# A change to a kernel

A Trainium2 kernel in raw Bass. Each change is traced through the code before it is run; then its result is given, and at the end why.

## The inputs

From the reference program:

~~~python
D_MODEL = 1024
BATCH = 1
SEQ = 128
DEPTH = 2
DEC_BATCH = 1
DEC_SEQ = 512
PAST_LEN = 128
GRID_W = 64
N_AB_LAYERS = (DEPTH + 1) // 2
N_CD_LAYERS = DEPTH // 2
MIX_WIDTH = D_MODEL
HEAD_DIM = 64
ROPE_THETA = 10000.0
RMS_EPS = 1e-6
Q_BLOCK = 128
CONV_W = 4
CONV_LEFT = 2
CONV_RIGHT = CONV_W - 1 - CONV_LEFT
LRU_WIDTH = MIX_WIDTH // 2
LRU_BLOCKS = 8
LRU_BW = LRU_WIDTH // LRU_BLOCKS
LRU_C = 8.0
DIFF_HEADS = (MIX_WIDTH // 2) // (2 * HEAD_DIM)
DIFF_QK = DIFF_HEADS * 2 * HEAD_DIM
DIFF_V = DIFF_HEADS * 2 * HEAD_DIM
IN_AB = 2 * LRU_WIDTH + 2 * DIFF_QK + DIFF_V
DELTA_HEADS = 4
DELTA_DK = (MIX_WIDTH // 2) // DELTA_HEADS
DELTA_DV = DELTA_DK
DELTA_WIDTH = DELTA_HEADS * DELTA_DV
DELTA_CONV_CH = 2 * DELTA_HEADS * DELTA_DK + DELTA_WIDTH
DELTA_CHUNK = 64
GQA_HEADS = (MIX_WIDTH // 2) // HEAD_DIM
GQA_KV_HEADS = 2
GQA_GROUP = GQA_HEADS // GQA_KV_HEADS
GQA_WIDTH = GQA_HEADS * HEAD_DIM
N_EXPERTS = 16
EC_CAPACITY_FACTOR = 2
EXPERT_FF = D_MODEL // 2
~~~

The reference program's inputs, by name, type and shape:

~~~text
x_prompt: float32 [1, 128, 1024]
x_sample: float32 [1, 512, 1024]
state_lru: float32 [1, 1, 2, 512]
cache_diff_k: float32 [1, 1, 128, 4, 2, 64]
cache_diff_v: float32 [1, 1, 128, 4, 128]
state_delta: float32 [1, 1, 2, 4, 128, 128]
cache_gqa_k: float32 [1, 1, 128, 2, 64]
cache_gqa_v: float32 [1, 1, 128, 2, 64]
c: float32 [1, 1024]
c_ctx: float32 [1024]
norm1_g: float32 [2, 1024]
norm2_g: float32 [2, 1024]
w_mod: float32 [2, 1024, 6144]
b_mod: float32 [2, 6144]
w_in_ab: float32 [1, 1024, 2560]
lru_conv_w: float32 [1, 4, 512]
lru_conv_b: float32 [1, 512]
lru_wa: float32 [1, 2, 8, 64, 64]
lru_ba: float32 [1, 2, 512]
lru_wi: float32 [1, 2, 8, 64, 64]
lru_bi: float32 [1, 2, 512]
lru_lam: float32 [1, 2, 512]
diff_q_gain: float32 [1, 64]
diff_k_gain: float32 [1, 64]
diff_lam: float32 [1, 4, 64]
diff_sub_gain: float32 [1, 128]
w_in_cd: float32 [1, 1024, 2832]
delta_conv_w: float32 [1, 4, 1536]
delta_a_log: float32 [1, 2, 4]
delta_dt_bias: float32 [1, 2, 4]
delta_norm_g: float32 [1, 128]
gqa_q_gain: float32 [1, 64]
gqa_k_gain: float32 [1, 64]
w_out: float32 [2, 1024, 1024]
router_w: float32 [2, 1024, 16]
exp_w1: float32 [2, 16, 1024, 512]
exp_w3: float32 [2, 16, 1024, 512]
exp_w2: float32 [2, 16, 512, 1024]
~~~

## The kernel

This version passes the check below. Parts that the changes do not touch are left out, as marked.

~~~python
from contextlib import ExitStack
import concourse.bass as bass
from concourse import mybir
F32 = mybir.dt.float32
U32 = mybir.dt.uint32
ACT = mybir.ActivationFunctionType
ALU = mybir.AluOpType
AX_X = mybir.AxisListType.X
P = 128
D = 1024
KD = D // P
NS, NP = 512, 128
T = NS + NP
NT = T // P
ST = NS // P
HD = 64
PADW = NS + NP + 6
PS0, PP0 = 2, NS + 5
UW = PADW - 3
UP0 = NS + 3
NE, CAPS, CAPP = 16, 64, 16
CAP = CAPS + CAPP
FF = 512
FT = FF // P
# ... lines 25 to 28 left out
WHOLE = ("ident", "ones", "cum0", "cum1", "block")
BLOCKS = ["ident", "neg0", "neg1"] + [f"level{e}{s}" for e in range(2) for s in range(6)]
# ... lines 31 to 35 left out
    def add(self, name, pair=None):
# ... lines 37 to 49 left out
def build(nc, io, outs):
    with ExitStack() as ctx:
# ... lines 52 to 54 left out
        def S(name):
            if name not in sems:
                sems[name] = ctx.enter_context(nc.semaphore("s_" + name))
            return sems[name]
# ... lines 59 to 80 left out
        strips = sb("strips", [P, NE])
        sm = sb("sm", [P, 640])
        AR = 23480
        arena = sb("arena", [P, AR])
        C = {n: cst[:, i, :] for i, n in enumerate(WHOLE)}
        C64 = {n: cst64[:, i, :] for i, n in enumerate(BLOCKS)}
        ident, ones = C["ident"], C["ones"]
        def ar(off, *shape):
            n = 1
            for x in shape:
                n *= x
            assert off + n <= AR, (off, n)
            v = arena[:, off:off + n]
            if len(shape) == 2:
                v = v.rearrange("p (a b) -> p a b", b=shape[1])
            elif len(shape) == 3:
                v = v.rearrange("p (a b c) -> p a b c", b=shape[1], c=shape[2])
            return v
# ... lines 99 to 106 left out
        hs = sm[:, 0:8]
        nlam = sm[:, 8:9]
        hba, hbi = sm[:, 16:24], sm[:, 24:32]
        spt = sm[:, 32:112]
        stl = sm[:, 112:120]
        smx = sm[:, 120:160]
# ... lines 113 to 116 left out
        ssq = sm[:, 160:200]
        sps = sm[:, 200:208]
        anl = sm[:, 208:216]
# ... lines 120 to 130 left out
        def filled(eng, name):
            pair, n = units.of[name]
            eng.wait_ge(pair_full[pair], n)
            return PSUM[:, pair, :]
        def release(ins, name):
            ins.then_inc(pair_free[units.of[name][0]], 1)
        def emptied(eng, name):
            pair, n = units.of[name]
            eng.wait_ge(pair_free[pair], n)
# ... lines 140 to 175 left out
        for l in range(2):
# ... lines 177 to 183 left out
            for s in range(6):
                slot_uses[s] += NE // 2
# ... lines 186 to 222 left out
        def setup_late_dma(act):
# ... lines 224 to 237 left out
            for l in range(2):
                act.dma_start(wr[:, l, :, 0:NE], io["router_w"][l].rearrange("(k p) e -> p k e", p=P)).then_inc(q, 16)
        wg = ar(10000, 16, P).rearrange("p (q c) m -> p q c m", c=4)
        def setup_gates_dma(act):
            q = S("late_here")
            for r in range(2):
                for i, w in enumerate(("lru_wa", "lru_wi")):
                    for half in range(2):
                        src = io[w][0, r].rearrange("(t h) c d -> h c t d", h=2)[half]
                        act.dma_start(wg[64 * half:64 * half + 64, 2 * r + i, :, 64 * half:64 * half + 64],
                                      src).then_inc(q, 16)
        LATE_ALL = 16 * (19 + 8)
        def setup_pe(pe):
            pe.wait_ge(S("cols_here"), 16 * 3)
            ps = take(pe, "cols")
            pe.transpose(ps[:, 0:P], ar(6000, 128), ident)
            finish(pe.transpose(ps[:, 512:628], ar(6200, 128)[0:116, :], ident[0:116, 0:116]), "cols")
# ... lines 255 to 257 left out
        def keep_busy(pe, ps, n):
            for _ in range(n):
                pe.matmul(ps[:, 0:512], ident, cst[:, 0:4, :].rearrange("p a b -> p (a b)"), start=True, stop=True)
        def flip_in_pe(pe, tag):
            for k in range(KD):
                ps = take(pe, (tag, k))
                for t in range(NT):
                    last = pe.transpose(ps[:, t * P:t * P + P], rows[:, t, k * P:k * P + P], ident)
                finish(last, (tag, k))
        def mark(v):
            return v.memset(smx[:, 36:37], 0.0)
        def copy(eng, dst, src):
            return eng.activation(dst, src, ACT.Copy) if eng is nc.scalar else eng.tensor_copy(dst, src)
        def flip_in_read(eng, tag, part):
            for k in range(part, KD, 2):
                release(copy(eng, xT[:, k, :], filled(eng, (tag, k))[:, 0:T]), (tag, k))
# ... lines 274 to 288 left out
        negl = sm[:, 216:224]
# ... lines 290 to 303 left out
        def setup_dve(v, step):
# ... lines 305 to 310 left out
            release(v.tensor_copy(cA[:, :], ps[:, 0:P]), "cols")
            v.tensor_reduce(strips[:, :], ident.rearrange("p (q r) -> p r q", r=32)[:, 0:NE, :], AX_X, ALU.add)
            flip_in_read(v, "x_in", 1)
        def setup_late_dve(v, step):
# ... lines 315 to 327 left out
            step(v.tensor_tensor(sps[:, 4:5], sps[:, 3:4], sps[:, 2:3], ALU.subtract))
# ... lines 329 to 332 left out
        def setup_pool(g):
            g.wait_ge(S("zeroed"), 1)
            filled(g, ("mod_rows", 3))
            for half, tiles in enumerate((slice(0, 2), slice(2, NT))):
# ... lines 337 to 340 left out
        modsum = sm[:, 616:624]
# ... lines 342 to 356 left out
        def mod_turn_pe(pe, i, pair=None):
# ... lines 358 to 360 left out
            for f in range(4):
                last = pe.transpose(ps[:, f * P:f * P + P], mrow[i % 2][:, f * P:f * P + P], ident)
            finish(last, u)
        def mod_act(act, i):
# ... lines 365 to 367 left out
            release(copy(act, mrow[i % 2], filled(act, u)[:, 0:512]), u)
# ... lines 369 to 380 left out
        def late_mod_turn(pe, i, row):
# ... lines 382 to 384 left out
            for f in range(4):
                last = pe.transpose(ps[:, f * P:f * P + P], row[:, f * P:f * P + P], ident)
# ... lines 387 to 392 left out
        def late_mod_dve(v, step, i):
            u = ("late_turn", i)
            mod_sums(v, step, i, b_filled(v, u))
            b_release(mark(v), u)
        def mod_sums(v, step, i, ps):
            _, l, m, h = all_mods[i]
            c0 = 8 * m + 4 * h
# ... lines 400 to 402 left out
            b = cA[:, 32 + 48 * l + c0:32 + 48 * l + c0 + 4].unsqueeze(2).broadcast_to((P, 4, 2))
            step(v.tensor_tensor(modt[:, l, c0:c0 + 4, :], sums, b, ALU.add))
# ... lines 405 to 410 left out
        def mod_keep_act(act, i):
            u = ("mod", i)
            ps = filled(act, u)[:, 0:512].rearrange("p (f q r) -> p f q r", q=4, r=32)[:, :, :, 0:2]
            release(act.activation(mod_raw(i), ps, ACT.Copy), u)
        def mod_kept_dve(v, step, i):
            _, l, m, h = all_mods[i]
            emptied(v, ("mod", i))
            c0 = 8 * m + 4 * h
            sums = modsum.rearrange("p (f g) -> p f g", g=2)
            step(v.tensor_reduce(sums, mod_raw(i).rearrange("p f q r -> p f r q"), AX_X, ALU.add))
            b = cA[:, 32 + 48 * l + c0:32 + 48 * l + c0 + 4].unsqueeze(2).broadcast_to((P, 4, 2))
            step(v.tensor_tensor(modt[:, l, c0:c0 + 4, :], sums, b, ALU.add))
# ... lines 423 to 427 left out
        def mod_dve(v, step, i):
            _, l, m, h = all_mods[i]
            u = ("mod", i)
            c0 = 8 * m + 4 * h
# ... lines 432 to 436 left out
            b = cA[:, 32 + 48 * l + c0:32 + 48 * l + c0 + 4].unsqueeze(2).broadcast_to((P, 4, 2))
            if i == 0:
                emptied(v, "cols")
            release(v.tensor_tensor(modt[:, l, c0:c0 + 4, :], sums, b, ALU.add), u)
# ... lines 441 to 453 left out
        seg = ((0, NS), (NS, T))
# ... lines 455 to 467 left out
        root5 = sm[:, 9:14]
        diag5 = ar(20000, T)
        def norm_spread_pe(pe, l, n):
# ... lines 471 to 473 left out
            pe.matmul(ps[:, 0:NS], ones, diag5[:, 0:NS], start=True, stop=True)
            finish(pe.matmul(ps[:, NS:T], ones, diag5[:, NS:T], start=True, stop=True), u)
        def norm_spread_act(act, l, n):
            u = ("nrb", l, n)
            release(copy(act, rstd, filled(act, u)[:, 0:T]), u)
# ... lines 479 to 501 left out
        def norm_root_act(act, l, n):
            ps = filled(act, ("nrm", l, n))
            release(act.activation(root5, ps[:, 0:NT], ACT.Sqrt, scale=1.0 / D, bias=1e-6), ("nrm", l, n))
            if (l, n) == (0, 1):
                mod_act(act, 14)
        def norm_shift_act(act, l, n):
            for k in H_ACT:
                normed(act, l, n, k)
                for g in range(2):
                    a, b = seg[g]
# ... lines 512 to 520 left out
        def norm_rstd_dve(v, step, l, n):
            emptied(v, ("nrm", l, n))
            step(v.reciprocal(root5, root5))
            v.tensor_tensor(diag5.rearrange("p (t c) -> p t c", c=P), ident.unsqueeze(1).broadcast_to((P, NT, P)),
                            root5.unsqueeze(2).broadcast_to((P, NT, P)), ALU.mult).then_inc(S("n_diag"), 1)
        def norm_scale_dve(v, l, n):
            def shifted(k):
                normed(v, l, n, k)
                for g in range(2):
                    a, b = seg[g]
# ... lines 531 to 543 left out
        def proj_T_one(pe, l, c, f):
# ... lines 545 to 549 left out
            if l == 0 and c == 0 and f == 0:
                for k in range(KD):
                    h_here(pe, l, 0, k)
                    pe.matmul(ps[:, 0:NS], lhs(k), hT[:, k, 0:NS], start=(k == 0), stop=(k == KD - 1))
                    last = pe.matmul(ps[:, NS:T], lhs(k), hT[:, k, NS:T], start=(k == 0), stop=(k == KD - 1))
                finish(last, u)
                return
            mmk(pe, ps[:, 0:NS], lhs, lambda k: hT[:, k, 0:NS])
            finish(mmk(pe, ps[:, NS:T], lhs, lambda k: hT[:, k, NS:T]), u)
# ... lines 559 to 583 left out
        def read_T_one(eng, l, c, dst, f, padded):
            u = ("pT", l, c, f)
            ps = filled(eng, u)
            if padded:
                copy(eng, dst[:, f, PS0:PS0 + NS], ps[:, 0:NS]).then_inc(S("pad_evac" + str(f % 2)), 1)
                release(copy(eng, dst[:, f, PP0:PP0 + NP], ps[:, NS:T]), u)
            else:
                release(copy(eng, dst[:, f, :], ps[:, 0:T]), u)
# ... lines 592 to 595 left out
        def read_R_one(eng, l, c, dst, tp):
# ... lines 597 to 600 left out
            release(copy(eng, dst[:, 2 * tp:2 * tp + m, :], ps.rearrange("p (a b) -> p a b", a=2)[:, 0:m, 0:n]), u)
# ... lines 602 to 609 left out
        def pads_dve(v, step, pad):
            step(v.memset(pad[:, :, 0:2], 0.0))
            step(v.memset(pad[:, :, PS0 + NS:PP0], 0.0))
            step(v.memset(pad[:, :, PADW - 1:PADW], 0.0))
        def conv_dve(v, step, out, src, w, b):
            if b is None:
                step(v.tensor_scalar(out, src[:, 0:UW], w(0), None, ALU.mult))
            else:
                step(v.tensor_scalar(out, src[:, 0:UW], w(0), b, ALU.mult, ALU.add))
            for tap in range(1, 4):
                ins = v.scalar_tensor_tensor(out=out, in0=src[:, tap:tap + UW], scalar=w(tap), in1=out,
# ... lines 621 to 624 left out
        def gates_pe(pe, i):
# ... lines 626 to 629 left out
            for q in (2 * (i % 2), 2 * (i % 2) + 1):
                u = ("gate", ct, q)
                ps = take(pe, u)
                pe.matmul(ps[:, 0:NS], wg[:, q, ct, :], uT[:, ct, 0:NS], start=True, stop=True)
                finish(pe.matmul(ps[:, NS:UW], wg[:, q, ct, :], uT[:, ct, NS:UW], start=True, stop=True), u)
        def lru_gates_act(act, step, i):
# ... lines 636 to 642 left out
            release(act.activation(tr, filled(act, ("gate", ct, 2 * d))[:, 0:UW], ACT.Tanh, scale=0.5,
                                   bias=hba[:, c8:c8 + 1]), ("gate", ct, 2 * d))
            release(act.activation(ti, filled(act, ("gate", ct, 2 * d + 1))[:, 0:UW], ACT.Tanh, scale=0.5,
# ... lines 646 to 796 left out
        def lru_scan_dve(v, step, j):
# ... lines 798 to 803 left out
            r = slice(None, None, 1 if d == 0 else -1)
            step(v.tensor_tensor_scan(h[:, 0:NS][:, r], a[:, 0:NS][:, r], ti[:, 0:NS][:, r],
# ... lines 806 to 811 left out
            if d == 1:
                step(v.tensor_tensor(uT[:, ct, 0:NS], hfb[0][:, 0:NS], hfb[1][:, 0:NS], ALU.add))
                step(v.tensor_tensor(uT[:, ct, NS:T], hfb[0][:, UP0:UW], hfb[1][:, UP0:UW], ALU.add))
        pscr = ar(19728, NT * 8, HD)
        oscr = ar(19728, 512)
        def rope_dve(v, step, x, nh, scr):
# ... lines 818 to 821 left out
            for t in range(ST):
# ... lines 823 to 828 left out
                v.tensor_tensor(x1[:, t], a, b, ALU.subtract)
# ... lines 830 to 840 left out
        def hn_act(act, src, scr, eps_scale, ss):
            hn_count[0] += 1
            k = hn_count[0]
            act.activation(scr, src, ACT.Square).then_inc(S("hn_sq"), 1)
# ... lines 845 to 864 left out
        def o_apply(v, step, x, rs, gain, gate_rows=None):
            x4 = x.rearrange("p (h d) -> p h d", d=P)
            step(v.tensor_tensor(x4, x4, rs.unsqueeze(2).broadcast_to((P, 4, P)), ALU.mult))
            ins = v.tensor_tensor(x4, x4, gain.unsqueeze(1).broadcast_to((P, 4, P)), ALU.mult)
            if gate_rows is not None:
                step(ins)
                ins = v.tensor_tensor(x, x, gate_rows, ALU.mult)
# ... lines 872 to 879 left out
        def diff_act(act, step):
            act.wait_ge(S("y_first"), 4)
            for h in range(4):
                release(copy(act, kT[:, h, :], filled(act, ("kT", h))[:, 0:768]), ("kT", h))
            def exps(i, c):
# ... lines 885 to 889 left out
                release(act.activation(pb[i % 2][:, c, 0:n], filled(act, u)[:, 0:n], ACT.Exp,
                                       bias=nmax(i, c), accum_out=psum_of(i, c)), u)
            def dy_read(t):
                u = ("dyT", t)
                release(copy(act, hT[:, 4:8, t * P:t * P + P],
                             filled(act, u)[:, 0:512].rearrange("p (h c) -> p h c", c=P)), u)
            def turned(i):
# ... lines 897 to 900 left out
                release(copy(act, aT[i % 2][:, 0:n], filled(act, u)[:, 0:n]), u)
            for i in range(len(ITS) + 4):
                if i < len(ITS):
                    exps(i, 0)
                if 0 <= i - 2 < len(ITS):
                    turned(i - 2)
# ... lines 907 to 924 left out
        def diff_rows_dve(v, step, j):
# ... lines 926 to 930 left out
            mark(v).then_inc(S(("dq_done", "cache_k_ready")[j]), 1)
            rope_dve(v, step, x[:, 0:ST], 8, ar(2584, 2048))
            if j:
                mark(v).then_inc(S("qk_rows"), 1)
        def diff_dve(v, step):
# ... lines 936 to 938 left out
            for h in range(4):
                release(v.tensor_copy(qT[:, h, :], filled(v, ("qT", h))[:, 0:T]), ("qT", h))
# ... lines 941 to 955 left out
            def rows_out(i):
                t, h = ITS[i]
                release(v.tensor_scalar(osb[:, t, h * P:h * P + P], filled(v, ("do", i))[:, 0:P], rsum(i), None,
# ... lines 959 to 981 left out
        def diff_pe(pe):
# ... lines 983 to 986 left out
            for h in range(4):
                u = ("kT", h)
                ps = take(pe, u)
                c = slice(h * P, h * P + P)
                pe.transpose(ps[:, 0:P], dk_c[:, c], ident)
                for t in range(NT):
                    last = pe.transpose(ps[:, (t + 1) * P:(t + 2) * P], kr[:, t, c], ident)
# ... lines 994 to 996 left out
                for t in range(NT):
                    last = pe.transpose(ps[:, t * P:t * P + P], qr[:, t, c], ident)
# ... lines 999 to 1025 left out
            def dy_turn(t):
# ... lines 1027 to 1029 left out
                for h in range(4):
                    last = pe.transpose(ps[:, h * P:h * P + P], osb[:, t, h * P:h * P + P], ident)
                finish(last, u)
            def turn(i):
# ... lines 1034 to 1036 left out
                for j in range(NT if ITS[i][0] < ST else 1):
                    last = pe.transpose(ps[:, j * P:j * P + P], pb[i % 2][:, 0, j * P:j * P + P], ident)
# ... lines 1039 to 1041 left out
            for i in range(len(ITS) + 3):
                if i < len(ITS):
                    scores(i, 0)
                if 0 <= i - 2 < len(ITS):
                    turn(i - 2)
                if i < 2:
                    keep_busy(pe, PSUM[:, 2, :], 3 if i == 0 else 2)
                if i < len(ITS):
                    scores(i, 1)
                if 0 <= i - 3 < len(ITS):
                    rows(i - 3)
            keep_busy(pe, bank_of(7), 3)
            for t in range(NT):
                dy_turn(t)
        def layer0_outputs(g):
            g.wait_ge(S("cache_k_ready"), 1)
            g.dma_start(outs["new_cache_diff_k"].rearrange("a b t h c d -> t (a b h c d)"), kr[:, ST, :])\
                .then_inc(S("caches"), 16)
            for tp in range(3):
                emptied(g, ("pR", 0, 4, tp))
            g.dma_start(outs["new_cache_diff_v"].rearrange("a b t h d -> t (a b h d)"), vr[:, ST, :])\
                .then_inc(S("caches"), 16)
            g.wait_ge(S("y_first"), 4)
            with nc.allow_non_contiguous_dma(reason="a small state"):
                g.dma_start(outs["new_state_lru"][0, 0].rearrange("r (c p) -> p (r c)", p=P), stl)\
                    .then_inc(S("caches"), 16)
        def out_pe(pe, l):
            if l == 0:
                pe.wait_ge(S("y_here"), 4)
                for t in range(NT):
                    emptied(pe, ("dyT", t))
            else:
                layer1_ready(pe)
            for c in range(2):
                w = arrived(pe, ("out", l, c, 0))
                for f in range(4):
                    u = ("out", l, 4 * c + f)
                    ps = take(pe, u)
                    lhs = lambda k: w[:, k, f * P:f * P + P]
                    mmk(pe, ps[:, 0:NS], lhs, lambda k: hT[:, k, 0:NS])
                    finish(mmk(pe, ps[:, NS:T], lhs, lambda k: hT[:, k, NS:T]), u)
                chunk_last["out", l, c, 0] = u
        def add_gated(v, l, m, k, ps, u):
            a, b = seg[0]
            v.scalar_tensor_tensor(out=xT[:, k, a:b], in0=ps[:, a:b], scalar=modt[:, l, 8 * m + k, 0:1],
                                   in1=xT[:, k, a:b], op0=ALU.mult, op1=ALU.add).then_inc(S("x_half"), 1)
            a, b = seg[1]
            release(v.scalar_tensor_tensor(out=xT[:, k, a:b], in0=ps[:, a:b], scalar=modt[:, l, 8 * m + k, 1:2],
                                           in1=xT[:, k, a:b], op0=ALU.mult, op1=ALU.add), u)
        def residual_dve(v, step, l, kind):
            nl, nn = (l, 1) if kind == "out" else (l + 1, 0)
            for k in range(KD):
                u = (kind, l, k)
                add_gated(v, l, 2 if kind == "out" else 5, k, filled(v, u), u)
                if k >= 2 and kind == "out":
                    norm_add(v, nl, nn, k - 1)
# ... lines 1098 to 1109 stand in the diff
        hrow = ar(12800, NT, D)
        rows_m = ar(12800, NT, D)
        xrow = ar(12800, NT, D)
        grow = ar(17920, D)
        def route_pe(pe, l):
            u = ("logit", l)
            ps = take(pe, u)
            if l == 0:
                mod_rows_pe(pe, 15)
            else:
                keep_busy(pe, ps, 2)
            for k in range(KD):
                h_here(pe, l, 1, k)
                out = ps[32 * (k % 4):32 * (k % 4) + 32, :]
                pe.matmul(out[:, 0:NS], wr[:, l, k, :], hT[:, k, 0:NS], start=(k < 4), stop=(k >= 4))
                last = pe.matmul(out[:, NS:T], wr[:, l, k, :], hT[:, k, NS:T], start=(k < 4), stop=(k >= 4))
            finish(last, u)
            for t in range(NT):
                u = ("hr", l, t)
                ps = take(pe, u)
                for k in range(KD):
                    last = pe.transpose(ps[:, k * P:k * P + P], hT[:, k, t * P:t * P + P], ident)
                finish(last, u)
                if t == 0:
                    emptied(pe, ("logit", l))
                    u = ("lrow", l)
                    ps = take(pe, u)
                    for j in range(NT):
                        last = pe.matmul(ps[:, NE * j:NE * j + NE], logits4[:, j * P:j * P + P], strips[:, :],
                                         start=True, stop=True)
                    finish(last, u)
            if l == 0:
                mod_turn_pe(pe, 14)
                mod_turn_pe(pe, 15)
                mod_rows_pe(pe, 16)
            pe.wait_ge(S("aff"), l + 1)
# ... lines 1146 to 1152 stand in the diff
                    u = ("xr", t)
                    ps = take(pe, u)
                    for k in range(KD):
                        last = pe.transpose(ps[:, k * P:k * P + P], xT[:, k, t * P:t * P + P], ident)
                    finish(last, u)
            if l == 1:
                pe.wait_ge(S("x_half"), 24)
                for k in range(4, KD):
                    emptied(pe, ("out", 1, k))
                residual_rows((0, 1, 2))
            if l == 0:
                for i in range(17, 20):
                    mod_rows_pe(pe, i)
                    mod_turn_pe(pe, i - 1)
                mod_turn_pe(pe, 19)
# ... lines 1168 to 1177 stand in the diff
        def beside_first_pe(pe, l):
            if l == 0:
                return
            for g in range(2):
                u = ("grow", g)
                ps = take(pe, u, 1 + g)
                for k in range(KD):
                    col = modt[:, 1, 40 + k, g:g + 1].broadcast_to((P, P))
                    last = pe.matmul(ps[:, k * P:k * P + P], col, ident, start=True, stop=True)
                finish(last, u)
        def beside_first_act(act, l):
            if l == 0:
                return
            for g in range(2):
                u = ("grow", g)
                r = (slice(0, CAPS), slice(CAPS, CAP))[g]
                release(copy(act, grow[r], filled(act, u)[r]), u)
        def route_act(act, step, l):
            if l == 0:
                mod_act(act, 15)
            act.activation(sps[:, 6:7], sps[:, 0:1], ACT.Exp)
            for t in range(NT):
                u = ("hr", l, t)
                release(copy(act, hrow[:, t, :], filled(act, u)), u)
                if t == 0:
                    act.wait_ge(S("lg_sub"), l + 1)
                    act.activation(lg, lg, ACT.Exp).then_inc(S("lg_exp"), 1)
            if l == 0:
                mod_keep_act(act, 14)
                mod_keep_act(act, 15)
                for i in range(16, 20):
                    mod_act(act, i)
                    if i > 16:
                        mod_keep_act(act, i - 1)
                mod_keep_act(act, 19)
            if l == 1:
                act.wait_ge(S("h_stored"), 32)
                for t in range(NT):
                    u = ("xr", t)
                    release(copy(act, xrow[:, t, :], filled(act, u)), u)
# ... lines 1218 to 1251 stand in the diff
            g.dma_start(DR["h", l].rearrange("(t p) d -> p t d", p=P), hrow).then_inc(S("h_stored"), 16)
        xe = [hflat[0:CAP, 1024 * i:1024 * i + 1024] for i in range(2)]
        ye = [hflat[0:CAP, 2048 + 1024 * i:3072 + 1024 * i] for i in range(2)]
        xeT = [ar(20000 + 640 * i, 2, 4 * CAP) for i in range(2)]
        hid = [ar(21280 + 320 * i, FT, CAP) for i in range(2)]
        slu = [hflat[:, 4096 + 320 * i:4416 + 320 * i].rearrange("p (f t) -> p f t", f=FT) for i in range(2)]
        PER = (1, 1, 2, 1)
        lin = [PSUM[:, 1, 0:FT * CAP].rearrange("p (f t) -> p f t", f=FT),
               PSUM[:, 2, :].rearrange("p (h b) -> p h b", h=2)[:, :, 0:2 * CAP].rearrange("p h (f t) -> p h f t", f=2)]
        lin_of = lambda j, f: lin[1][:, f // 2, f % 2, :] if j else lin[0][:, f, :]
        def moe_pe(pe, l):
            while units.next % 4:
                u = ("skip", l, units.next)
                take(pe, u)
                units.uses[units.of[u][0]] -= 1
            base = list(units.uses)
            moe_base[l] = base
            def take_at(pair, i, n):
                pe.wait_ge(pair_free[pair], i * PER[pair] + (base[pair] + n))
            def gather_T(i, par):
                pe.wait_ge(S(f"gathered{par}"), (i - par) * 8 + (16 + 128 * l))
                take_at(0, i, 0)
                ps = PSUM[:, 0, :]
                for k in range(KD):
                    o = 512 * (k // 4) + CAP * (k % 4)
                    last = pe.transpose(ps[:, o:o + CAP], xe[par][:, k::KD], ident[0:CAP, 0:CAP])
                last.then_inc(pair_full[0], 1)
            def expert(i, par, nxt):
                s = 3 - 3 * par
                w1, w3 = (slots[s + j].rearrange("p (k n) -> p k n", n=FF) for j in range(2))
                w2 = slots[s + 2].rearrange("p (k n) -> p k n", n=D)
                pe.wait_ge(pair_free[0], i + (base[0] + 1))
                for j, w in enumerate((w1, w3)):
                    pe.wait_ge(w_here[s + j], (i - par) * 8 + 16 * (slot_of["exp", l, s + j] + 1))
                    take_at(1 + j, i, 0)
                    for f in range(FT):
                        for k in range(KD):
                            rhs = xeT[par][:, k // 4, CAP * (k % 4):CAP * (k % 4) + CAP]
                            for c in range(0, P, 64):
                                last = pe.matmul(lin_of(j, f)[c:c + 64, :], w[:, k, f * P + c:f * P + c + 64], rhs,
                                                 start=(k == 0), stop=(k == KD - 1))
                        if f == FT - 1 or (j, f) == (1, 1):
                            last.then_inc(pair_full[1 + j], 1)
                if nxt is not None:
                    gather_T(nxt, 1 - par)
                pe.wait_ge(w_here[s + 2], (i - par) * 8 + 16 * (slot_of["exp", l, s + 2] + 1))
                take_at(3, i, 0)
                for f0, f1 in ((0, 2), (2, FT)):
                    pe.wait_ge(pair_free[2], i * 2 + (base[2] + f1 // 2))
                    for half in range(2):
                        for f in range(f0, f1):
                            last = pe.matmul(PSUM[0:CAP, 3, 512 * half:512 * half + 512], hid[par][:, f, :],
                                             w2[:, f, 512 * half:512 * half + 512], start=(f == 0), stop=(f == FT - 1))
                last.then_inc(pair_full[3], 1)
            take_at(0, 0, 0)
# ... lines 1307 to 1310 left out
            with pe.Fori(0, NE // 2 - 1) as i:
                expert(i * 2, 0, i * 2 + 1)
                expert(i * 2 + 1, 1, i * 2 + 2)
            expert(NE - 2, 0, NE - 1)
            expert(NE - 1, 1, None)
            for pair in range(4):
                units.uses[pair] = base[pair] + NE * PER[pair]
        def moe_act_run(act, l):
            base = moe_base[l]
            def xt(i, par):
                act.wait_ge(pair_full[0], i + (base[0] + 1))
                ps = PSUM[:, 0, :].rearrange("p (a b) -> p a b", a=2)[:, :, 0:4 * CAP]
                act.activation(xeT[par], ps, ACT.Copy).then_inc(pair_free[0], 1)
            def expert(i, par, nxt):
                act.wait_ge(pair_full[1], i + (base[1] + 1))
                act.activation(slu[par], lin[0], ACT.Silu).then_inc(pair_free[1], 1)
                if nxt is not None:
                    xt(nxt, 1 - par)
                if l == 1:
                    return
                act.wait_ge(pair_full[3], i + (base[3] + 1))
                act.wait_ge(S(f"y_room{par}"), (i - par) * 8 + 16)
                act.activation(ye[par][:, 0:512], PSUM[0:CAP, 3, 0:512], ACT.Copy, scale=gateT[:, bass.ds(i, 1)])\
                    .then_inc(S("y_low"), 1)
            emptied(act, ("gi", l))
            xt(0, 0)
            beside_first_act(act, l)
            with act.Fori(0, NE // 2 - 1) as i:
                expert(i * 2, 0, i * 2 + 1)
                expert(i * 2 + 1, 1, i * 2 + 2)
            expert(NE - 2, 0, NE - 1)
            expert(NE - 1, 1, None)
        def moe_dve(v, step, l):
            base = moe_base[l]
            def expert(i, par):
                v.wait_ge(pair_free[1], i + (base[1] + 1))
                for h in range(2):
                    f = slice(2 * h, 2 * h + 2)
                    v.wait_ge(pair_full[2], i * 2 + (base[2] + h + 1))
                    v.tensor_tensor(hid[par][:, f, :], slu[par][:, f, :], lin[1][:, h], ALU.mult)\
                        .then_inc(pair_free[2], 1)
                v.wait_ge(pair_full[3], i + (base[3] + 1))
                if l == 1:
                    v.wait_ge(S(f"out_room{par}"), (i - par) * 16 + 16)
                    v.scalar_tensor_tensor(out=ye[par], in0=PSUM[0:CAP, 3, :], scalar=gateT[:, bass.ds(i, 1)],
                                           in1=grow[0:CAP], op0=ALU.mult, op1=ALU.mult).then_inc(pair_free[3], 1)
                    return
                v.wait_ge(S("y_low"), i + 1)
                v.tensor_scalar(ye[par][:, 512:1024], PSUM[0:CAP, 3, 512:1024], gateT[:, bass.ds(i, 1)], None,
                                ALU.mult).then_inc(pair_free[3], 1)
            emptied(v, ("gi", l))
            if l == 0:
                for i in range(14, 20):
                    mod_kept_dve(v, step, i)
            if l == 1:
                for g in range(2):
                    emptied(v, ("grow", g))
            with v.Fori(0, NE // 2) as i:
                expert(i * 2, 0)
# ... lines 1370 to 1376 stand in the diff
                if e >= 2:
                    g.wait_ge(pair_full[0], base[0] + e - 1)
                g.indirect_dma_start(xe[e % 2], None, DR["h", l], off(e)).then_inc(S(f"gathered{e % 2}"), 16)
            for e in range(3):
                gather(e)
            if l == 1:
                for t in range(NT):
                    emptied(g, ("xr", t))
                g.dma_start(outs["y_sample"][0].rearrange("(t p) d -> p t d", p=P), xrow[:, 0:ST, :])\
                    .then_inc(S("out_room0"), 16)
                g.dma_start(outs["y_prompt"][0], xrow[:, ST, :]).then_inc(S("out_room1"), 16)
            for e in range(NE):
                if e + 3 < NE:
                    gather(e + 3)
                g.wait_ge(pair_free[3], base[3] + e + 1)
                if l == 1:
                    if e:
                        g.wait_ge(S(f"out_room{(e - 1) % 2}"), 32 * ((e - 1) // 2 + 1) + 16)
                    else:
                        g.wait_ge(S("out_room0"), 16)
                        g.wait_ge(S("out_room1"), 16)
                    room = S(f"out_room{e % 2}")
                    g.indirect_dma_start(outs["y_sample"][0], bass.IndirectOffsetOnAxis(ap=idxT[0:CAPS, e:e + 1], axis=0),
                                         ye[e % 2][0:CAPS], None, compute_op=ALU.add).then_inc(room, 16)
                    g.indirect_dma_start(outs["y_prompt"][0],
                                         bass.IndirectOffsetOnAxis(ap=idx_p[:, e:e + 1], axis=0),
                                         ye[e % 2][CAPS:CAP], None, compute_op=ALU.add).then_inc(room, 16)
                    continue
                if e:
                    g.wait_ge(S(f"y_room{(e - 1) % 2}"), 16 * ((e - 1) // 2 + 1) + 16)
                g.indirect_dma_start(DR["m"], off(e), ye[e % 2], None, compute_op=ALU.add)\
                    .then_inc(S(f"y_room{e % 2}"), 16)
        def read_by_now(sp, c):
            u = chunk_last[c]
            (b_filled if u[0] == "late" else filled)(sp, u)
        def load_stream(sp):
            for c, s, prev in loads:
                if c[0] != "experts":
                    if prev is not None:
                        if prev[0] == "experts":
                            l = prev[1]
                            sp.wait_ge(pair_full[1 + s], moe_base[l][1 + s] + NE * PER[1 + s])
                        else:
                            read_by_now(sp, prev)
                    if c == chunks[0][1]:
                        sp.wait_ge(S("x_here"), 16 * NT)
                    if c == chunks[1][1]:
                        sp.wait_ge(S("m_quarter3"), 16)
                    src, n = chunk_src(c)
                    sp.dma_start(chunk(c), src.rearrange("(k p) n -> p k n", p=P)).then_inc(w_here[s], 16)
                    if c == ins[0][0]:
                        setup_late_dma(sp)
                        sp.wait_ge(S("zeroed"), 2)
                        setup_gates_dma(sp)
                    if c == wouts[c[1]][1]:
                        filled(sp, ("dyT", ST) if c[1] == 0 else ("cyT", 3))
# ... lines 1433 to 1437 left out
        def load_expert(sp, l, i, par, j, wait):
# ... lines 1439 to 1444 left out
            if j == 2:
                dst, src = slots[s].rearrange("p (k n) -> p k n", n=D), w[:, bass.ds(i * FT, FT), :]
            else:
                dst, src = slots[s].unsqueeze(1), w[:, bass.ds(i, 1), :]
            sp.dma_start(dst, src).then_inc(w_here[s], 16)
        def experts_stream(sp, l, prev):
# ... lines 1451 to 1454 left out
            with sp.Fori(1, NE // 2) as i:
# ... lines 1456 to 1458 left out
        def gather_sum_act(act, l):
            for par in range(2):
                act.wait_ge(S(f"y_room{par}"), 16 + 128)
            for pair in range(4):
                act.wait_ge(pair_free[pair], moe_base[l][pair] + NE * PER[pair])
# ... lines 1464 to 1470 left out
        def sum_pe(pe, l):
# ... lines 1472 to 1474 left out
            for k in range(KD + 3):
                if k < KD:
# ... lines 1477 to 1480 left out
                    for t in range(NT):
                        last = pe.transpose(ps[:, t * P:t * P + P], rows_m[:, t, k * P:k * P + P], ident)
# ... lines 1483 to 1490 left out
        def outputs_sp(sp, n_out):
            for par in range(2):
                sp.wait_ge(S(f"out_room{par}"), 16 + 32 * NE // 2)
# ... lines 1494 to 1530 left out
        beta = sm[:, 256:296]
        gdec = sm[:, 296:336]
        gsm = sm[:, 336:496]
        eG = sm[:, 496:536]
        eGL = sm[:, 536:576]
        bG = sm[:, 576:616]
        alog_dtb = sm[:, 624:640]
# ... lines 1538 to 1554 left out
        def gqa_act(act, step):
            for g in range(4):
                release(copy(act, gqT[:, g, :], filled(act, ("gqT", g))[:, 0:T]), ("gqT", g))
            def exps(j, e):
# ... lines 1559 to 1567 left out
                release(act.activation(gp[j % 2][:, e, 0:n], filled(act, u)[:, 0:n], ACT.Exp, bias=nmax(j, e),
                                       accum_out=psum_of(j, e)), u)
            def turned(j):
# ... lines 1571 to 1574 left out
                release(copy(act, gaT[j % 2][:, 0:n], filled(act, u)[:, 256:256 + n]), u)
            for i in range(len(GP) + 2):
                if 0 <= i - 2 < len(GP):
                    turned(i - 2)
# ... lines 1579 to 1581 left out
        def decay_dve(v, step):
# ... lines 1583 to 1586 left out
            for x in range(2):
                for c, r in enumerate((slice(0, CK), slice(CK, P))):
# ... lines 1589 to 1596 left out
            for c, r in enumerate((slice(0, CK), slice(CK, P))):
# ... lines 1598 to 1611 left out
        def gqa_rows_dve(v, step, j):
            rs = ar(20888, 2048)
            if j == 1:
                hn_dve(v, step, 3, zq, gscr, ssq, 8, HD, gqg)
                mark(v).then_inc(S("gq_done"), 1)
# ... lines 1617 to 1619 left out
            mark(v).then_inc(S("cache_k_ready"), 1)
# ... lines 1621 to 1626 left out
            mark(v).then_inc(S("qk_rows"), 1)
        def gqa_dve(v, step):
            for n in range(2):
                release(v.tensor_copy(gkT[:, n, :], filled(v, ("gkT", n))[:, 0:768]), ("gkT", n))
# ... lines 1631 to 1670 left out
        def gqa_pe(pe):
            pe.wait_ge(S("qk_rows"), 2)
            pe.wait_ge(S("gqa_cache"), 32)
            for g in range(4):
                u = ("gqT", g)
                ps = take(pe, u)
                for t in range(NT):
                    last = pe.transpose(ps[:, t * P:t * P + P], z2[:, t, 16 + g * P:16 + g * P + P], ident)
                finish(last, u)
            for n in range(2):
                u = ("gkT", n)
                ps = take(pe, u)
                pe.transpose(ps[:, 0:P], cdup[:, n * P:n * P + P], ident)
                for t in range(NT):
                    last = pe.transpose(ps[:, (t + 1) * P:(t + 2) * P], kdup[:, t, n * P:n * P + P], ident)
# ... lines 1686 to 1692 left out
            def scores(j, e):
# ... lines 1694 to 1696 left out
                r = slice(64 * e, 64 * e + 64)
# ... lines 1698 to 1703 left out
            def turn(j, e):
# ... lines 1705 to 1708 left out
                for b in range(nk):
# ... lines 1710 to 1713 left out
                    ins = pe.transpose(out, gp[j % 2][:, e, b * P:b * P + P], ident)
# ... lines 1715 to 1753 left out
        HALF = [slice(0, CK), slice(CK, P)]
# ... lines 1755 to 1797 left out
        def conv_pe(pe):
            for ct in range(12):
# ... lines 1800 to 1803 left out
                for m in range(NT):
                    out = ps[:, m * P:m * P + P]
                    if m < ST:
                        for h, r in enumerate(HALF):
                            o = P * (m if h == 0 else 3 - m) + CK * h
                            last = pe.matmul(out[r], c[:, o:o + CK], ident, start=True, stop=True)
                    else:
                        last = pe.transpose(out, c[:, UP0:UP0 + P], ident)
                finish(last, u)
        def conv_read(eng, ct):
# ... lines 1814 to 1817 left out
            release(copy(eng, dst, filled(eng, u)[:, 0:T].rearrange("p (t c) -> p t c", c=P)), u)
        def read_gate(eng, part):
            for tp in range(3):
                if (tp + 3) % 2 == part:
                    u = ("pR", 1, 3, tp)
                    ps = filled(eng, u)
                    if tp == 2:
                        release(copy(eng, gate[:, ST, :], ps[:, 0:512]), u)
# ... lines 1826 to 1832 left out
                    release(ins, u)
        def heads4(x):
            return x.rearrange("p t (h d) -> p t h d", d=P)
        def dec_sums(pe, ps, j):
            pe.matmul(heads64(ps[:, 0:256]), C["block"], a64(j), start=True, stop=False)
            return pe.matmul(heads64(ps[:, 0:256]), ident, scal(neg_g, j, CK), start=False, stop=True)
# ... lines 1839 to 1852 left out
        def delta_pe(pe):
# ... lines 1854 to 1856 left out
            def kq(m):
                pe.wait_ge(S("dn_rows"), 1 if m in (0, 3) else 2)
                for u, x, b in ((("kT", m), dk, 1), (("qT", m), dq, 3)):
                    ps = b_take(pe, u, b)
                    for h in range(4):
                        last = pe.transpose(ps[:, h * P:h * P + P], x[:, m, h * P:h * P + P], ident)
# ... lines 1863 to 1878 left out
            def qd(j):
# ... lines 1880 to 1882 left out
                for h in range(4):
                    last = pe.transpose(ps[:, h * P:h * P + P], qe(j)[:, h, :], ident)
                b_finish(last, u)
            def am(j):
# ... lines 1887 to 1891 left out
                for h in range(4):
                    for r, other in (HALF, HALF[::-1]):
                        pe.matmul(ps[other, CK * h:CK * h + CK], C64["ident"][r, :], am64(j)[r, h, :],
                                  start=True, stop=True)
                        last = pe.matmul(pt[r, CK * h:CK * h + CK], am64(j)[r, h, :], C64["ident"][r, :],
# ... lines 1897 to 2033 left out
            for b in range(4):
                u = ("cyT", b)
                ps = take(pe, u)
                for m in range(NT):
# ... lines 2038 to 2041 left out
                    last = pe.transpose(out, oacc[:, m, b * P:b * P + P], swap if m in (2, 3) else ident)
# ... lines 2043 to 2055 left out
        def delta_act(act, step):
# ... lines 2057 to 2139 left out
            for b in range(4):
                release(copy(act, hT[:, b, :], filled(act, ("cyT", b))[:, 0:T]), ("cyT", b))
        def diag(v, j):
            v.tensor_tensor(a64(j), over_heads(C64["ident"]), scal(gsm, j, CK), ALU.mult).then_inc(S("dl_diag"), 1)
        def dec_read(v, step, j):
            e, u = j % 2, ("dec", j)
            ps = heads64((filled if j < 2 else b_filled)(v, u)[:, 0:256])
            step(v.tensor_tensor(a64(j), over_heads(C64[f"neg{e}"]), ps, ALU.subtract))
            (release if j < 2 else b_release)(v.tensor_tensor(qk64(j), ps, over_heads(C64[f"neg{1 - e}"]), ALU.add), u)
        def decay_sums_dve(v, step):
            mark(v).then_inc(S("dl_g"), 1)
            ps = filled(v, "G")
            step(v.tensor_copy(gsm[:, 0:120], ps[:, 0:120]))
            release(v.tensor_copy(gsm[:, 120:160], ps[:, 592:632]), "G")
            emptied(v, "G")
            v.tensor_tensor(eGL, gsm[:, 40:80], gsm[:, 0:40], ALU.subtract).then_inc(S("dl_gsm"), 1)
# ... lines 2156 to 2162 left out
        def delta_dve(v, step):
            for ct in range(8):
                conv_read(v, ct)
            for c in range(2):
                step(v.tensor_copy(swap[:, CK * c:CK * c + CK], ident[:, CK - CK * c:P - CK * c]))
# ... lines 2168 to 2175 left out
            def unit_rows(tiles):
# ... lines 2177 to 2181 left out
                mark(v).then_inc(S("dn_rows"), 1)
# ... lines 2183 to 2195 left out
            def x_first(j):
# ... lines 2197 to 2201 left out
                one = C64["ident"].unsqueeze(1).unsqueeze(1).broadcast_to((P, 2, 4, CK))
                b_release(v.tensor_tensor(x, one, two_of64(j % 2), ALU.subtract), ut)
                b_emptied(v, ut)
            def x_next(j, s):
                ut = ("xT", j, s)
                b_filled(v, ut)
                if s < 5:
                    x = xxt(j).rearrange("p (k x) -> p k x", k=2)
                    b_release(v.tensor_tensor(x, x, two_of(j % 2), ALU.subtract), ut)
                else:
                    x = xxt(j)[:, 256:512]
                    b_release(v.tensor_tensor(x, x, two_of(j % 2)[:, 1, :], ALU.subtract), ut)
                b_emptied(v, ut)
            def values_new(j):
# ... lines 2216 to 2219 left out
                b_release(v.tensor_tensor(u_all(j), u_all(j), ps, ALU.subtract), u)
# ... lines 2221 to 2502 left out
def layout(inputs):
# ... lines 2504 to 2512 left out
    t = np.arange(NS)
# ... lines 2514 to 2524 left out
def program(nc, arrays):
    io = {k: nc.dram_tensor("in_" + k, v.shape, F32, kind="ExternalInput").ap() for k, v in arrays.items()}
# ... lines 2527 to 2536 left out
~~~

## The check

Each version is built for the chip and then run in the instruction-level simulator with its race detector on. The run must end, and the outputs must be finite and agree with the reference within bounds. A version can fail by a data race, a semaphore race, a deadlock, NaN or inf, wrong values, a read of memory that it has not written, or a refusal by the build. The simulator fills memory that was never written with NaN and refuses most reads of bytes that still belong to an earlier tile.

## Change 1, to the kernel above

~~~diff
--- before.py
+++ after.py
@@ -1098,12 +1098,16 @@
             if kind == "out":
                 norm_add(v, nl, nn, KD - 1)
             v.wait_ge(S("x_half"), 8 * (2 * l + (1 if kind == "out" else 2)))
-        lg = ar(18700, NT, NE)
+        lgp = ar(18620, NT, 32)
+        lg = lgp[:, :, 0:NE]
         logits4 = ar(18800, T)
-        affT = logits4[0:NE, :]
-        g16 = ar(19500, CAP)[0:NE, :]
-        i16 = ar(19600, CAP)[0:NE, :].bitcast(U32)
-        i16f = ar(19700, CAP)[0:NE, :]
+        aff = logits4[0:96, 0:256]
+        best, best_i, best_f = ar(19500, CAPS)[0:96, :], ar(19600, CAPS)[0:96, :].bitcast(U32), ar(19700, CAPS)[0:96, :]
+        turned, turned_f = (ar(20008 + CAPS * i, CAPS)[0:96, :] for i in range(2))
+        half_ge, half_d = ar(19300, NE)[0:CAPS, :], ar(19316, NE)[0:CAPS, :]
+        best_c = ar(20140, CAPS)[0:96, :]
+        low_half = ar(19332, 32)
+        first_of = sm[0:96, 224:225]
         gateT = ar(19968, NE)[0:CAP, :]
         idxT = ar(19984, NE)[0:CAP, :].bitcast(U32)
         idx_p = ar(19900, NE)[0:CAPP, :].bitcast(U32)
@@ -1146,7 +1150,8 @@
             u = ("affT", l)
             ps = take(pe, u)
             for t in range(NT):
-                last = pe.transpose(ps[0:NE, t * P:t * P + P], lg[:, t, :], ident)
+                q, c = t // 2, P * (t % 2)
+                last = pe.matmul(ps[32 * q:32 * q + 32, c:c + P], lgp[:, t, :], ident, start=True, stop=True)
             finish(last, u)
             def residual_rows(tiles):
                 for t in tiles:
@@ -1168,10 +1173,15 @@
             pe.wait_ge(S("top"), l + 1)
             u = ("gi", l)
             ps = take(pe, u)
-            pe.transpose(ps[0:CAP, 0:16], g16, ident[0:NE, 0:NE])
-            last = pe.transpose(ps[0:CAP, 16:32], i16f, ident[0:NE, 0:NE])
+            pick = lambda out, src, r: pe.matmul(out, src, ident[0:96, r:r + NE], start=True, stop=True)
+            pick(ps[0:CAPS, 16:32], best_f, 0)
+            pick(ps[0:CAPS, 48:64], turned_f, 32)
+            pick(ps[CAPS:96, 16:32], best_f[:, 0:32], 64)
             if l == 1:
-                last = pe.transpose(ps[0:CAPP, 32:48], i16f[:, CAPS:CAP], ident[0:NE, 0:NE])
+                pick(ps[0:32, 64:80], best_f[:, 0:32], 64)
+            pick(ps[0:CAPS, 0:16], best, 0)
+            pick(ps[0:CAPS, 32:48], turned, 32)
+            last = pick(ps[CAPS:96, 0:16], best[:, 0:32], 64)
             finish(last, u)
             if l == 1:
                 residual_rows((3, 4))
@@ -1218,34 +1228,49 @@
         def route_dve(v, step, l):
             u = ("logit", l)
             release(v.tensor_copy(logits4, filled(v, u)[:, 0:T]), u)
+            v.memset(lgp[:, :, NE:32], 0.0)
+            if l == 0:
+                for q in range(3):
+                    v.memset(first_of[32 * q:32 * q + 32], 256.0 * q)
             u = ("lrow", l)
             ps = filled(v, u)[:, 0:80].rearrange("p (t e) -> p t e", e=NE)
             step(v.tensor_reduce(smx[:, 0:5], ps, AX_X, ALU.max))
             release(v.tensor_tensor(lg, ps, smx[:, 0:5].unsqueeze(2).broadcast_to((P, NT, NE)), ALU.subtract), u)
             emptied(v, u)
             mark(v).then_inc(S("lg_sub"), 1)
+            v.memset(aff[64:96, P:256], -1.0)
             v.wait_ge(S("lg_exp"), l + 1)
             step(v.tensor_reduce(smx[:, 5:10], lg, AX_X, ALU.add))
             step(v.reciprocal(smx[:, 5:10], smx[:, 5:10]))
             v.tensor_tensor(lg, lg, smx[:, 5:10].unsqueeze(2).broadcast_to((P, NT, NE)), ALU.mult)\
                 .then_inc(S("aff"), 1)
             u = ("affT", l)
-            release(v.tensor_copy(affT, filled(v, u)[0:NE, 0:T]), u)
+            ps = filled(v, u)
+            step(v.tensor_copy(aff[0:64], ps[0:64, 0:256]))
+            release(v.tensor_copy(aff[64:96, 0:P], ps[64:96, 0:P]), u)
             emptied(v, u)
-            for (a, b), c0, rounds in ((seg[0], 0, CAPS // 8), (seg[1], CAPS, CAPP // 8)):
-                for r in range(rounds):
-                    c = slice(c0 + 8 * r, c0 + 8 * r + 8)
-                    step(v.max(g16[:, c], affT[:, a:b]))
-                    step(v.max_index(i16[:, c], g16[:, c], affT[:, a:b]))
-                    step(v.match_replace(affT[:, a:b], g16[:, c], affT[:, a:b], -1.0))
-            step(v.tensor_copy(i16f, i16))
-            v.tensor_scalar(i16f[:, CAPS:CAP], i16f[:, CAPS:CAP], float(NS), None, ALU.add).then_inc(S("top"), 1)
+            for r in range(CAPS // 8):
+                c = slice(8 * r, 8 * r + 8)
+                step(v.max(best[:, c], aff))
+                step(v.max_index(best_i[:, c], best[:, c], aff))
+                step(v.match_replace(aff, best[:, c], aff, -1.0))
+            v.tensor_copy(turned, best[:, ::-1])
+            step(v.tensor_copy(best_c, best_i))
+            v.tensor_scalar(turned_f, best_c[:, ::-1], first_of, None, ALU.add)
+            step(v.tensor_scalar(best_f, best_c, first_of, None, ALU.add))
+            mark(v).then_inc(S("top"), 1)
             u = ("gi", l)
             ps = filled(v, u)
-            step(v.tensor_copy(gateT, ps[0:CAP, 0:16]))
+            step(v.tensor_copy(low_half[0:CAPS], ps[0:CAPS, 0:32]))
+            v.tensor_tensor(half_ge, low_half[0:CAPS, 0:16], ps[0:CAPS, 32:48], ALU.is_ge)
+            step(v.tensor_tensor(half_d, low_half[0:CAPS, 16:32], ps[0:CAPS, 48:64], ALU.subtract))
+            step(v.tensor_tensor(half_d, half_d, half_ge, ALU.mult))
+            step(v.tensor_tensor(idxT[0:CAPS], half_d, ps[0:CAPS, 48:64], ALU.add))
+            v.tensor_copy(idxT[CAPS:CAP], ps[CAPS:CAP, 16:32]).then_inc(S("picked"), 1)
             if l == 1:
-                step(v.tensor_scalar(idx_p, ps[0:CAPP, 32:48], float(-NS), None, ALU.add))
-            release(v.tensor_copy(idxT, ps[0:CAP, 16:32]), u)
+                step(v.tensor_scalar(idx_p, ps[0:CAPP, 64:80], float(-NS), None, ALU.add))
+            step(v.tensor_tensor(gateT[0:CAPS], low_half[0:CAPS, 0:16], ps[0:CAPS, 32:48], ALU.max))
+            release(v.tensor_copy(gateT[CAPS:CAP], ps[CAPS:CAP, 0:16]), u)
         def route_pool(g, l):
             for t in range(NT):
                 emptied(g, ("hr", l, t))
@@ -1370,7 +1395,7 @@
                 expert(i * 2 + 1, 1)
         def moe_pool(g, l):
             base = moe_base[l]
-            emptied(g, ("gi", l))
+            g.wait_ge(S("picked"), l + 1)
             g.wait_ge(S("h_stored"), 16 * (l + 1))
             off = lambda e: bass.IndirectOffsetOnAxis(ap=idxT[:, e:e + 1], axis=0)
             def gather(e):
~~~

### Trace

1. The diff, in order.
 - Buffers: `lgp` 18620..18780 (5x32), with `lg` its first 16 columns. `aff` is rows 0:96, columns 0:256 of `logits4` (18800..19056). `best` 19500..19564, `best_i` 19600..19664, `best_f` 19700..19764, `turned` 20008..20072, `turned_f` 20072..20136, `best_c` 20140..20204, `half_ge` 19300, `half_d` 19316, `low_half` 19332..19364, `first_of` sm column 224.
 - `route_pe`, affT: transposes become matmuls into PSUM rows 32q, columns 0 or 128.
 - `route_pe`, gi: `pick` matmuls into columns 0:64, and 64:80 for l=1.
 - `route_dve`: pad memsets, 8 rounds of max on 96 rows, a merge of two halves, semaphore `picked`.
 - `moe_pool`: `emptied(g, ("gi", l))` becomes `g.wait_ge(S("picked"), l + 1)`.

2. Do the new buffers collide with each other or with known neighbours? `half_ge`, `half_d` and `low_half` lie in `logits4` columns 500..564. These were read by the lrow matmuls, which precede `filled(v, ("lrow", l))`. `aff` uses only columns 0:256. `idx_p` 19900..19916, `gateT` 19968..19984 and `idxT` 19984..20000 stay clear of `turned` at 20008. `grow` covers 17920..18944, thus `lgp` and part of `aff`, but ACT writes it after `emptied(act, ("gi", l))`, when the readers of both are finished.

3. `turned`, `turned_f` and `best_c` lie inside `xeT[0]` (20000..20640) and `diag5` (20000..20640). Can ACT overwrite them before PE reads? ACT's `xt(0, 0)` follows `emptied(act, ("gi", l))`; that release is DVE's last copy, after `filled(v, ("gi", l))`, so every pick has ended. For `diag5`, the nrb matmuls end before `rstd`, hence before the normalised hT and the logits. Closed. Where `mod_raw` lies is left out. It is written during l=0 routing; its DVE readers at the start of `moe_dve` run beside ACT's write of `xeT[0]`, so the shared range would have conflicted already. Only 18620..18700 is newly claimed and not excluded by a printed line.

4. Pads: are all bytes of `lgp` written before PE loads 32 columns? `v.memset(lgp[:, :, NE:32], 0.0)` is in both layers; columns 0:16 come from the subtract, ACT's Exp and the multiply carrying `S("aff")`. PE waits `S("aff"), l + 1`. The Trainium skill gives VectorE a strict FIFO, and several stepped instructions lie between the memset and that increment. ACT's in-place Exp touches only `lg`, disjoint from the pads. Closed.

5. affT by hand: t=0 gives q=0, c=0; t=1 q=0, c=128; t=2 q=1, c=0; t=3 q=1, c=128; t=4 q=2, c=0. The output is `lgp[:, t, :].T @ ident`, 32 rows by 128. Each is `start=True, stop=True`. The skill on PSUM says first_mm clears bits and not data over a bank and quadrant, so t=1 leaves the data of t=0 alone, and nothing accumulates. Rows 64:96, columns 128:256 are never written in PSUM. DVE copies `ps[0:64, 0:256]` and `ps[64:96, 0:P]` only; the other quarter of `aff` gets the memset of -1.0. That memset follows the lrow reads of `logits4`. No unwritten read.

6. Selection. Rows 0:16 hold tokens 0..255, rows 32:48 tokens 256..511, rows 64:80 the prompt. Round 0 writes columns 0:8, round 4 columns 32:40, round 7 columns 56:64, so `best` is full on 96 rows. Pad rows are zeros and yield finite ties. The prompt takes 64 of 128 positive values, so its -1 filler is not picked; only the first 16 are used. Every max, max_index and match_replace is stepped.

7. Indices: `first_of` is 0, 256, 512 on the three quadrants, memset at l=0. Sample second half: local+256. Prompt: local+512, equal to NS. Earlier `i16f` added NS as well, so the convention agrees. `negl` ends at 224 and `beta` begins at 256, so column 224 has no printed owner; some lines are left out.

8. Is `turned_f` ordered after `best_c`? `step(v.tensor_copy(best_c, best_i))` stands before both tensor_scalars. `turned` is an unstepped copy of `best`, whose last writer was stepped rounds before. `turned` and `turned_f` precede a stepped `best_f` and then the mark that increments `top` on the same FIFO. PE waits `top`. Closed.

9. Picks: lhsT is 96x64, rhs `ident[0:96, r:r+16]`, both from partition 0, output 64x16 equal to `src[r+n, m]`. r=0, 32, 64 select the three groups. Prompt outputs, the l=1 pick into columns 64:80 apart, go to partitions 64:96 with 32 columns: a legal column tile at 64. All 96 rows of each source are finite, so zero products do not spread NaN. All regions are disjoint, each `start=True`, `finish` is on the last, and matmuls complete in program order by the skill. Indices to 639 against an identity are small integers, exact in fp32.

10. Merge: the first half is descending and the second reversed, so max(A[i], B[63-i]) over i=0..63 is exactly the top 64 of the union. The index is `d*ge + high`: ge=1 gives low, ge=0 gives high; ties agree with max. Order within the list changes, but index and gate share the same slot. PSUM operands: `half_ge`, `half_d`, the add and the max each take one PSUM and one SBUF input, as the skill requires. Their SBUF inputs start in quadrant 0.

11. `half_ge` is unstepped before a use. The next instruction is a stepped subtract, and the multiply comes after that completes, so FIFO completion covers `half_ge` as well. `idxT[0:CAPS]` is stepped before the copy of `idxT[CAPS:CAP]` that carries `picked`. Prompt rows read `ps[64:80, 16:32]`, written.

12. Removed Pool wait: what did `emptied(gi)` cover? `idxT`: now `picked`, once per layer, values 1 and 2. hT, which `xe` appears to alias: its reads by the `hr` transposes precede `h_stored`, 16*(l+1), which remains. `idx_p` is written after `picked`, but its scatter first waits `pair_free[3]` at `base[3]+1`, incremented by DVE in `moe_dve`, after `idx_p`. `gateT` readers: ACT and DVE still wait for gi. `pair_full[0]` at `base[0]+1` for gather 2 counts past every earlier fill, so it cannot be met early.

13. Name scope: `turned` is also a function in `diff_act` and `gqa_act`, but local there. `affT`, `g16`, `i16` and `i16f` have no printed use left. PE waits `top` from DVE, DVE waits gi from PE, Pool waits `picked` from DVE: no cycle.

14. Nothing fails on the printed lines. The riskiest access is Pool's gather of `idxT` before gi is released, closed by `.then_inc(S("picked"), 1)` behind a stepped first write. What remains is unseen owners of 18620..18700 and sm column 224. The forecast is a pass.

Verdict before the run: it passes the check (chance of passing: 82 in 100).

### Result

The version passed the check. It also gave the right result on a Trainium2 chip.

## Why change 1 passed

A near version failed with a data race:

~~~text
RaceCondition: Single-core race (core 0)
WRITE(arena) without proper synchronization with prior op READ(arena) which is DVE instruction #486, but this WRITE is only synchronized with DVE instructions through #485.
Prior Instruction I-9381 : DVE TensorScalarPtr wait:S[s_dve_step]>=226 out=[dt.float32@arena_set+771224:[[23480, 32], [1, 64]]] in=[dt.float32@arena_set+771123:[[23480, 32], [-1, 64]], dt.float32@sm_set+20704:[[640, 32], [1, 1]]] op0=AluOpType.add reverse0=False op1=AluOpType.bypass reverse1=False apply_transpose=False is_tensor_scalar_addr=False is_scalar_tensor_tensor=False is_tensor_tensor_scan=False negate_second_output=False 
[cut]
~~~

From that version to this one (the hunks that bear on the fault; one other is left out):

~~~diff
--- before.py
+++ after.py
@@ -1104,6 +1104,7 @@
         aff = logits4[0:96, 0:256]
         best, best_i, best_f = ar(19500, CAPS)[0:96, :], ar(19600, CAPS)[0:96, :].bitcast(U32), ar(19700, CAPS)[0:96, :]
-        turned, turned_f = (ar(19800 + CAPS * i, CAPS)[0:96, :] for i in range(2))
+        turned, turned_f = (ar(20008 + CAPS * i, CAPS)[0:96, :] for i in range(2))
         half_ge, half_d = ar(19300, NE)[0:CAPS, :], ar(19316, NE)[0:CAPS, :]
+        best_c = ar(20140, CAPS)[0:96, :]
         low_half = ar(19332, 32)
         first_of = sm[0:96, 224:225]
@@ -1254,8 +1255,8 @@
                 step(v.max_index(best_i[:, c], best[:, c], aff))
                 step(v.match_replace(aff, best[:, c], aff, -1.0))
-            v.tensor_copy(turned[32:64], best[32:64, ::-1])
-            step(v.tensor_copy(best_f, best_i))
-            v.tensor_scalar(turned_f[32:64], best_f[32:64, ::-1], first_of[32:64], None, ALU.add)
-            step(v.tensor_scalar(best_f, best_f, first_of, None, ALU.add))
+            v.tensor_copy(turned, best[:, ::-1])
+            step(v.tensor_copy(best_c, best_i))
+            v.tensor_scalar(turned_f, best_c[:, ::-1], first_of, None, ALU.add)
+            step(v.tensor_scalar(best_f, best_c, first_of, None, ALU.add))
             mark(v).then_inc(S("top"), 1)
             u = ("gi", l)
~~~

The place that could most easily have broken is the index tail. `turned_f` is made by an unstepped `v.tensor_scalar(turned_f, best_c[:, ::-1], first_of, ...)`, and the very next instruction writes `best_f`. No wait separates the two. The race detector accepts this because `step(v.tensor_copy(best_c, best_i))` gives the read its own buffer (20140..20204), while the write goes to 19700..19764.

The near version read `best_f[32:64, ::-1]` and then ran `step(v.tensor_scalar(best_f, best_f, ...))` in place. The message names that read. Row 32 begins at 32 x 23480 = 751360. 771123 - 751360 = 19763 is the last word of `best_f`, stepped by -1. 771224 - 751360 = 19864 is the old `turned_f`. 20704 = 32 x 640 + 224 is `first_of`. The read is DVE #486, and the write is synchronised only through #485.

The writer is cut from the message; it is likely the in-place `best_f` instruction that follows.

The rule comes from the message: the checker wants proper synchronization (a wait or an explicit drain) between a read and a later overlapping write even on one engine, as here on DVE. Whether the near version would go wrong on a chip: not run.

The trace in hindsight. The forecast was right. Step 8 decided it, but only in part: it ordered `turned_f` after the write of `best_c`, and never asked whether the following write of `best_f` overlaps what the unstepped instruction reads. Step 1's separate ranges answer that. Step 14 ranked Pool's gather of `idxT` as riskiest, which is not where the near version broke.

Step 5 is false where it says "the other quarter of `aff`": rows 64:96 by columns 128:256 are 4096 of 24576 elements, one sixth. The memset still covers them.

Step 8 is false where it says that the last writer of `best` "was stepped rounds before": it is the `v.max(best[:, c], aff)` of the last round, with only the stepped `max_index` and `match_replace` between. The order still holds.

Step 3 is too narrow in "Only 18620..18700 is newly claimed": `g16`, `i16` and `i16f` held rows 0:16 alone, so rows 16:96 of `best`, `best_i` and `best_f` are newly claimed too.

Steps 3, 7 and 12 rested on left-out lines: `mod_raw` and the owners of 18620..18700, sm column 224, and the aliasing of `xe`. The pass settles these for the simulator; the chip run gave the right result too.

To carry over. When a change adds an unstepped instruction on one engine, check not only who wrote its inputs but whether the next instruction on that engine overwrites them. An in-place update of a buffer just read through another view, as `best_f` was here, needs a wait, an explicit drain or a separate copy to satisfy this checker.
